# A change to a kernel

A Trainium2 kernel in raw Bass. Each change is traced through the code before it is run; then its result is given, and at the end why.

## The inputs

From the reference program:

~~~python
D_MODEL = 1024
BATCH = 1
SEQ = 256
DEPTH = 2
GRID_W = 64
PLE_DIM = 256
N_EVEN = (DEPTH + 1) // 2
N_ODD = DEPTH // 2
EPS = 1e-6
RWKV_HEADS = 8
RWKV_HEAD_DIM = 64
RWKV_WIDTH = RWKV_HEADS * RWKV_HEAD_DIM
DECAY_RANK = 64
ICLR_RANK = 64
GATE_RANK = 128
RWKV_SHIFT_COLS = 3 * RWKV_WIDTH + DECAY_RANK + ICLR_RANK
RWKV_COLS = RWKV_SHIFT_COLS + GATE_RANK
RWKV_GN_EPS = 64e-5
HYENA_WIDTH = D_MODEL - RWKV_WIDTH
HYENA_COLS = 3 * HYENA_WIDTH
SHORT_CONV = 3
FILTER_EMB = 17
FILTER_HIDDEN = 64
DECAY_MIN = math.log(1e-2) / 1.5
DECAY_MAX = math.log(1e-2) / 0.3
IN_COLS = RWKV_COLS + HYENA_COLS
NA_HEADS = 16
NA_HEAD_DIM = D_MODEL // NA_HEADS
NA_WIN_ROWS_MAX = 8
NA_WIN_COLS = 16
D_FF = 2816
FFN_CONV = 3
CTX_LEN = 256
N_MOD = 9
ROPE_THETA = 10000.0
BLOCK_Q = 128
GQA_HEADS = 6
GQA_KV_HEADS = 2
GQA_HEAD_DIM = 64
GQA_Q = GQA_HEADS * GQA_HEAD_DIM
GQA_KV = GQA_KV_HEADS * GQA_HEAD_DIM
GQA_IN = GQA_Q + 2 * GQA_KV
CONV_DIM = 256
CONV_GROUPS = 4
CONV_WIDTH = 3
def setup_inputs(seed=0):
    out = dict(first_inputs(seed))
    for name, value in second_inputs(seed + 1).items():
        if name != "x":
            out[name + "_2"] = value
    return out
def setup_inputs(seed=0):
    import zlib
    import numpy as np
    out = dict(_drawn_inputs(seed))
    spreads = {}
    factors = {'rwkv_w_up': 4.934,
     'rwkv_a0': 4.645,
     'rwkv_k_k': 8.0,
     'rwkv_k_a': 8.0,
     'rwkv_ln_w': 8.0,
     'rwkv_ln_b': 8.0,
     'hy_f_freq': 3.119,
     'na_norm': 8.0,
     'na_q_g': 8.0,
     'na_k_g': 8.0,
     'na_rpb': 4.855,
     'ffn_norm': 3.578,
     'ffn_conv_b': 3.535,
     'ple_norm': 8.0,
     'ctx_2': 5.774,
     'b_mod_2': 3.608,
     'g_norm_2': 8.0,
     'gqa_g_q_2': 64.0,
     'gqa_g_k_2': 64.0,
     'conv_b_2': 64.0,
     'mla_g_cq_2': 64.0,
     'mla_g_ckv_2': 64.0,
     'mla_w_uq_2': 4.699,
     'mla_g_qn_2': 64.0,
     'mla_g_kn_2': 64.0,
     'mla_g_qr_2': 64.0,
     'mla_g_kr_2': 64.0}
    for name, (base, spread) in spreads.items():
        noise = np.random.default_rng([zlib.crc32(name.encode()), seed]).standard_normal(out[name].shape)
        drawn = base * np.exp(spread * noise) if base else spread * noise
        out[name] = __import__('jax').numpy.asarray(drawn.astype(out[name].dtype))
    for name, factor in factors.items():
        out[name] = (out[name] * factor).astype(out[name].dtype)
    return out
~~~

## The kernel

This version passes the check below. Parts that the changes do not touch are left out, as marked.

~~~python
import math
from collections import namedtuple
import numpy as np
import concourse.bass as bass
from concourse import mybir
F32 = mybir.dt.float32
I32 = mybir.dt.int32
ALU = mybir.AluOpType
ACT = mybir.ActivationFunctionType
AX = mybir.AxisListType
D, L, CTX, DEPTH = 1024, 256, 256, 2
T2 = CTX + L
KT = D // 128
C = 512
RH, HD = 8, 64
CT = C // 128
NG = 2 * CT
# ... lines 18 to 22 left out
FT = D_FF // 128
# ... lines 24 to 50 left out
        self.sem = nc.alloc_semaphore(name)
        self.n = self.planned = 0
    def reserve(self, count):
        base, self.planned = self.planned, self.planned + count * self.step
        return lambda i: base + (i + 1) * self.step
    def on(self, instruction):
        instruction.then_inc(self.sem, self.step)
        self.n += self.step
# ... lines 59 to 62 left out
def area(t, at, *shape):
    n = int(np.prod(shape))
    assert at + n <= t.shape[1], (at, n, t.shape)
    v = t[:, at:at + n]
    if len(shape) == 2:
        v = v.rearrange("p (a b) -> p a b", a=shape[0])
    elif len(shape) == 3:
        v = v.rearrange("p (a b c) -> p a b c", a=shape[0], b=shape[1])
    elif len(shape) == 4:
        v = v.rearrange("p (a b c d) -> p a b c d", a=shape[0], b=shape[1], c=shape[2])
    return v
def build(nc, ins, out):
    te, ve, ac, gp, sp = nc.tensor, nc.vector, nc.scalar, nc.gpsimd, nc.sync
# ... lines 76 to 79 left out
    acc = [nc.alloc_psum_tensor(f"acc{b}", [128, 512], F32) for b in range(4)]
    aux = [nc.alloc_psum_tensor(f"aux{b}", [128, 512], F32) for b in range(4)]
# ... lines 82 to 85 left out
    work = nc.alloc_sbuf_tensor("sb_work", [128, 12800], F32)
# ... lines 87 to 90 left out
    blk64 = nc.alloc_sbuf_tensor("sb_blk64", [128, 128], F32)
# ... lines 92 to 95 left out
    small = nc.alloc_sbuf_tensor("sb_small", [128, 64], F32)
# ... lines 97 to 100 left out
    def cols(name, n=1, at=0):
        return col[:, COL[name] + at:COL[name] + at + n]
    def mm(o, lhsT, rhs, start=True, stop=True):
        return te.matmul(o, lhsT, rhs, start=start, stop=stop, skip_group_check=True)
# ... lines 105 to 112 left out
    acc_free = [signal(f"acc_free{b}") for b in range(4)]
    ones_set, eps_set = signal("ones_set"), signal("eps_set")
    v_step, a_step = signal("vector_step"), signal("scalar_step")
# ... lines 116 to 120 left out
        for _ in range(groups):
# ... lines 122 to 166 left out
        def __init__(self, t0, dst, gain, x_ready, shift=None, extra=None, squares=None, hooked=False):
# ... lines 168 to 195 left out
    def vector_scaled(N):
        ve.wait_ge(rstd_set.sem, N.rstd)
        W = T2 - N.t0
        for k in range(KT):
            for h, a, b in N.halves:
                scaled.on(ve.scalar_tensor_tensor(N.dst[:, k, a - N.t0:b - N.t0], x[:, k, a:b], N.gain(k, h),
                                                  rs_buf[:, 0:W][:, a - N.t0:b - N.t0], ALU.mult, ALU.mult))
    def scalar_norm(N):
        W = T2 - N.t0
# ... lines 205 to 207 left out
        for k in range(0, KT, 2) if not N.hooked else ():
            ac.wait_ge(N.x_ready[k][0].sem, N.x_ready[k][1])
            square_a.on(ac.activation(N.squares[:, k, :], x[:, k, N.t0:T2], ACT.Square))
        ac.preload_act_table_set(NAT_LOG)
        ac.wait_ge(sq_total.sem, N.total(KT - 1))
        a_step.on(ac.activation(rstd, N.bank[:, 0:W], ACT.Ln, scale=1.0 / D, bias=eps_col))
        ac.wait_ge(a_step.sem, a_step.n)
        rstd_set.on(ac.activation(rstd, rstd, ACT.Exp, scale=-0.5))
        if N.shift is None:
            return
        for k in range(KT):
            for i, (h, a, b) in enumerate(N.halves):
                ac.wait_ge(scaled.sem, N.scaled(k * N.n + i))
                y = N.dst[:, k, a - N.t0:b - N.t0]
                shifted.on(ac.activation(y, y, ACT.Identity, bias=N.shift(k, h)))
    def tensor_norm_tile(N, k):
        sq = N.squares[:, k % 2, :] if N.hooked else N.squares[:, k, :]
        te.wait_ge(N.sq[k][0].sem, N.sq[k][1])
        sq_total.on(mm(N.bank[:, 0:T2 - N.t0], ones[:], sq, k == 0, k == KT - 1))
# ... lines 227 to 229 left out
    def scalar_square(N, k):
# ... lines 231 to 233 left out
        square_a.on(ac.activation(N.squares[:, k % 2, :], x[:, k, N.t0:T2], ACT.Square))
# ... lines 235 to 242 left out
    def vector_add_back(groups, t0, t1):
        for k, g in enumerate(groups):
            ve.wait_ge(acc_full.sem, g.done_at)
            acc_free[g.bank].on(ve.tensor_tensor(x[:, k, t0:t1], acc[g.bank][:, 0:t1 - t0], x[:, k, t0:t1], ALU.add))
# ... lines 247 to 267 left out
    mix_norm = Norm(CTX, xv_l, lambda k, h: cols("mix_norm", 1, k), [(x_in, 16)] * KT, extra=(eps_set, 1))
# ... lines 269 to 282 left out
    def tensor_filter(i):
# ... lines 284 to 291 left out
        elif i < 7:
# ... lines 293 to 296 left out
        elif i < 11:
# ... lines 298 to 305 left out
    def vector_filter(i):
        if i < 3:
# ... lines 308 to 311 left out
            v_step.on(ve.tensor_scalar(y, aux[0][0:64, 0:L], cols(f"fb{i + 1}")[0:64], cols("freq")[0:64], ALU.add, ALU.mult))
# ... lines 313 to 326 left out
        elif i < 7:
# ... lines 328 to 330 left out
        elif i < 11:
# ... lines 332 to 336 left out
        elif i == 11:
# ... lines 338 to 346 left out
    def scalar_filter(i):
# ... lines 348 to 350 left out
        elif i == 11:
            ac.wait_ge(filt_ss.sem, filt_ss_at(0))
            a_step.on(ac.activation(f_rn, f_rn, ACT.Ln, bias=eps_col))
            ac.wait_ge(a_step.sem, a_step.n)
            filt_rn.on(ac.activation(f_rn, f_rn, ACT.Exp, scale=-0.5))
    def tensor_idle(n):
        for _ in range(n):
# ... lines 358 to 369 left out
    def vector_mix_in():
        v_step.on(ve.memset(zr[:, :, 0:1], 0.0))
        for n, g in enumerate(mix_groups):
            vector_filter(n)
            ps = acc[g.bank][:, 0:L]
# ... lines 375 to 378 left out
            elif n > 13:
# ... lines 380 to 382 left out
                v_step.on(ve.scalar_tensor_tensor(d[:, 1:L], ps[:, 0:L - 1], cols("short_w", 1, t), d[:, 1:L], ALU.mult, ALU.add))
                ve.wait_ge(v_step.sem, v_step.n)
                acc_free[g.bank].on(ve.scalar_tensor_tensor(d[:, 0:L - 1], ps[:, 1:L], cols("short_w", 1, 24 + t), d[:, 0:L - 1], ALU.mult, ALU.add))
    def scalar_mix_in():
        for n, g in enumerate(mix_groups):
            scalar_filter(n)
            ps = acc[g.bank][:, 0:L]
# ... lines 390 to 393 left out
            elif n == 13:
                acc_free[g.bank].on(ac.activation(gd, ps, ACT.Sigmoid))
            else:
                t = n - 14
                mid_tap.on(ac.activation(uhy[:, t, :], ps, ACT.Identity, scale=cols("short_w", 1, 12 + t), bias=cols("short_b", 1, t)))
# ... lines 399 to 405 left out
    def tensor_hyena(other):
        other.to(2)
# ... lines 408 to 413 left out
        other.to(4)
        te.wait_ge(ctx_in.sem, 32)
        te.wait_ge(hy_tm.sem, hy_tm_at(1))
        for n in range(8):
# ... lines 418 to 424 left out
            if n in HY_FILL:
                other.to(HY_FILL[n])
        te.wait_ge(hy_prod.sem, hy_prod_at(0))
        for ct in range(4):
# ... lines 429 to 432 left out
        other.to(14)
    def vector_hyena(other):
# ... lines 435 to 437 left out
        other.to(8)
# ... lines 439 to 443 left out
        other.to(10)
# ... lines 445 to 449 left out
        other.to(12)
        ve.wait_ge(filt_rn.sem, filt_rn_at(0))
        for ct in range(4):
            ve.wait_ge(hy_inv.sem, hy_inv_at(ct))
            v_step.on(ve.tensor_scalar(h_row, s_fm[:, ct, :], cols("hy_bias", 1, ct), None, ALU.mult))
# ... lines 455 to 458 left out
        other.to(14)
    def scalar_hyena(other):
        other.to(2)
# ... lines 462 to 464 left out
        other.to(4)
        for n in range(8):
            ac.wait_ge(hy_dft.sem, hy_dft_at(n))
            hy_spec.on(ac.copy(spec[:, n // 2, n % 2, :], aux[n % 4][:]))
            if n in HY_FILL:
                other.to(HY_FILL[n])
    sw, aa, gg = area(work, 0, NG, L), area(work, 2048, NG, L), area(work, 4096, CT, L)
    up, gup = area(work, 5120, 2, C), area(work, 6144, C)
    wad, gd2 = area(work, 6656, 2, L), area(work, 7168, L)
    gd_moved, wad_set, wad_tanh = signal("gate_input_moved"), signal("lora_input_set"), signal("lora_tanh_set")
    gd_moved_at, wad_set_at, wad_tanh_at = gd_moved.reserve(1), wad_set.reserve(2), wad_tanh.reserve(1)
# ... lines 476 to 482 stand in the diff
        up_in.on(gp.dma_start(up[64:128], ins["rwkv_a_up"][0].rearrange("d r c -> r d c")))
        up_in.on(gp.dma_start(gup, ins["rwkv_g_up"][0]))
    def vector_lora():
        ve.wait_ge(zr_copied.sem, zr_at(12))
        for d in range(2):
            v_step.on(ve.tensor_tensor(wad[:, d, :], zr[:, 24 + d, 0:L], zr[:, 24 + d, 1:L + 1], ALU.subtract))
            ve.wait_ge(v_step.sem, v_step.n)
            wad_set.on(ve.scalar_tensor_tensor(wad[:, d, :], wad[:, d, :], cols("mu", 1, 24 + d), zr[:, 24 + d, 1:L + 1], ALU.mult, ALU.add))
    def scalar_gate_input():
        ac.wait_ge(filt_ready.sem, filt_ready_at(3))
# ... lines 493 to 514 stand in the diff
            ct, d = divmod(n, 2)
            if n >= 2:
                te.wait_ge(lora_read.sem, lora_read_at(n - 2))
            mm(aux[2 * (n % 2)][:, 0:L], up[0:64, d, 128 * ct:128 * ct + 128], wad[0:64, d, :])
# ... lines 519 to 529 stand in the diff
    sil, pick = area(work, 12416, KT, 32), area(work, 12672, 2, 2)
    side = rope[:, 2, 384:512]
    bonus, ya = area(work, 0, CT, L), area(work, 1024, CT, L)
    st_next, tc = area(work, 2048, 2, 2, CH), area(work, 2304, 2, 2, CH)
    BA = 26 * (L + 1) + 4 * L
# ... lines 535 to 542 left out
    omka = small[:, 8:16]
    b0, b1 = acc[0], acc[1]
    scan_banks = [acc_free[b].planned for b in range(2)]
    sil_set, pick_set = signal("condition_silu_set"), signal("partial_picker_set")
    sil_at, pick_at = sil_set.reserve(1), pick_set.reserve(1)
    NP = CT
    pd_cum, pd_key, pd_kksq = signal("decay_summed"), signal("key_mixed"), signal("key_squared")
    pd_cum_at, pd_key_at, pd_kksq_at = (s.reserve(NP) for s in (pd_cum, pd_key, pd_kksq))
    pd_norm, pd_clamp, pd_unit = signal("key_norm"), signal("key_norm_clamped"), signal("key_unit")
    pd_norm_at, pd_clamp_at, pd_unit_at = (s.reserve(NP) for s in (pd_norm, pd_clamp, pd_unit))
    pd_rk, pd_bonus, pd_bread, pd_ready = signal("bonus_product"), signal("bonus_summed"), signal("bonus_read"), signal("scan_operands_ready")
    pd_rk_at, pd_bonus_at, pd_bread_at, pd_ready_at = (s.reserve(NP) for s in (pd_rk, pd_bonus, pd_bread, pd_ready))
# ... lines 555 to 588 left out
    def vector_scan_setup():
        v_step.on(ve.memset(reset, 1.0))
        ve.wait_ge(v_step.sem, v_step.n)
        for c in range(L // CH):
            v_step.on(ve.memset(reset[:, CH * c:CH * c + 1], 0.0))
# ... lines 594 to 602 stand in the diff
            ve.wait_ge(v_step.sem, v_step.n)
# ... lines 604 to 609 stand in the diff
        ve.wait_ge(v_step.sem, v_step.n)
# ... lines 611 to 633 stand in the diff
        ve.wait_ge(v_step.sem, v_step.n)
        v_step.on(ve.tensor_tensor(kr[:, :, 0, :], kk, dm, ALU.mult))
        v_step.on(ve.tensor_tensor(t1, aa2, di, ALU.mult))
        ve.wait_ge(v_step.sem, v_step.n)
        pd_ready.on(ve.tensor_tensor(kk, kk, t1, ALU.mult))
        yield
        ve.wait_ge(pd_bonus.sem, pd_bonus_at(p))
        pd_bread.on(ve.tensor_tensor(t0, b1[:].rearrange("p (g t) -> p g t", g=2), v_, ALU.mult))
        ve.wait_ge(pd_bread.sem, pd_bread.n)
# ... lines 643 to 664 stand in the diff
    def tensor_prepare(p):
        yield
# ... lines 667 to 679 stand in the diff
    mod_row, mod_cols = signal("modulation_row_copied"), signal("modulation_columns")
    mod_row_at, mod_cols_at = mod_row.reserve(36), mod_cols.reserve(36)
    mod_rows = (rs_buf, rope[:, 3, :])
    def sync_modulation():
        for l, b, blk in mod_blocks:
            wv = ins["w_mod_2"][l].rearrange("(k p) n -> p k n", p=128)
            sync_load(blk, [(slots[blk.slot][:, :].rearrange("p (k n) -> p k n", k=KT), wv[:, :, b * 512:b * 512 + 512])])
    def tensor_modulation():
        def columns(j):
            g, row = mod_blocks[j][2].groups[0], mod_rows[j % 2]
            te.wait_ge(mod_row.sem, mod_row_at(j))
            for c in range(2):
                ins_ = mm(acc[g.bank][:, 4 * c:4 * c + 4], row[:, 128 * c:128 * c + 128], area(work, 12672, 4))
# ... lines 693 to 695 left out
        for j, (l, b, blk) in enumerate(mod_blocks):
# ... lines 697 to 701 left out
            for q in range(8):
                k, t = 2 * (q // 4) + q % 2, q % 4
                mm(acc[g.bank][32 * t:32 * t + 32, 0:256], sil[:, k, :], w[:, k, 256 * (t // 2):256 * (t // 2) + 256], q < 4, False)
            yield
            if j:
                columns(j - 1)
            for q in range(8):
                k, t = 4 + 2 * (q // 4) + q % 2, q % 4
                ins_ = mm(acc[g.bank][32 * t:32 * t + 32, 0:256], sil[:, k, :], w[:, k, 256 * (t // 2):256 * (t // 2) + 256], False, q >= 4)
            acc_full.on(ins_)
            yield
        columns(35)
        yield
    def scalar_modulation():
        for j, (l, b, blk) in enumerate(mod_blocks):
            g = blk.groups[0]
            yield
            ac.wait_ge(acc_full.sem, g.done_at)
            mod_row.on(ac.copy(mod_rows[j % 2][:, 0:256], acc[g.bank][:, 0:256]))
            yield
        yield
    def vector_modulation():
        def add(j):
# ... lines 725 to 727 left out
            acc_free[g.bank].on(ve.tensor_tensor(
                mod[:, at:at + 4, :].rearrange("p (n c) s -> p c n s", n=2), acc[g.bank][:, 0:8].rearrange("p (c n s) -> p c n s", c=2, n=2),
                cols("b_mod", 4, at).rearrange("p (n c) -> p c n", n=2).unsqueeze(3).to_broadcast([128, 2, 2, 2]), ALU.add))
        for j in range(36):
            yield
            if j:
                add(j - 1)
            yield
        add(35)
        yield
    class Fill:
        def __init__(self, steps):
            self.steps, self.taken = steps, 0
        def to(self, count):
            while self.taken < count:
                self.taken += 1
                next(self.steps, None)
    MOD_STEPS, MOD_EARLY = 36 * 2 + 1, 16
    def fill_at(p, point):
        return min(MOD_STEPS, MOD_EARLY + 14 * p + point * 14 // 18)
    def tensor_scan(p, other, ahead):
# ... lines 749 to 751 left out
        for src, at, sig in ((kk, 0, sc_bk), (k_, 2, sc_mk)):
# ... lines 753 to 761 left out
        for n, (src, bank) in enumerate(((v_, b0), (None, b1), (kk, aux[0]), (k_, aux[1]))):
# ... lines 763 to 770 left out
        other.to(fill_at(p, 2))
        te.wait_ge(sc_xt.sem, sc_xt_at(p))
        te.wait_ge(sc_tm.sem, sc_tm_at(4 * p))
        for u, hp, g, tt in UNITS:
            for par in range(2):
                ins_ = mm(b0[half(par), 64 * u:64 * u + 64], xt[half(par), u, :], ident[half(par), half(par)])
        sc_xit.on(ins_)
        other.to(fill_at(p, 4))
        for lv in range(1, 6):
# ... lines 780 to 786 left out
            if lv == 1:
                te.wait_ge(sc_tm.sem, sc_tm_at(4 * p + 1))
                te.wait_ge(sc_mn.sem, sc_mn_at(p))
                for u, hp, g, tt in UNITS:
                    for par in range(2):
                        ins_ = mm(b1[half(par), 64 * u:64 * u + 64], mn[half(par), u, 0:64], by_v[half(par), 2 * g + tt, half(hp)])
                sc_mv.on(ins_)
            next(ahead, None)
            other.to(fill_at(p, 3 + 2 * lv))
# ... lines 796 to 809 left out
            other.to(fill_at(p, 4 + 2 * lv))
        for _ in ahead:
            pass
        te.wait_ge(sc_xu.sem, sc_xu_at(5 * p + 4))
        te.wait_ge(sc_rhs.sem, sc_rhs_at(p))
        if p + 1 < NP:
            te.wait_ge(pd_clamp.sem, pd_clamp_at(p + 1))
            te.wait_ge(pd_bread.sem, pd_bread_at(p + 1))
        for u, hp, g, tt in UNITS:
            w = 128 * (2 * g + tt)
            for par in range(2):
                ins_ = mm((b0, b1)[hp][half(par), w:w + 128], xt[half(par), u, :], rhs[half(par), u, :])
# ... lines 822 to 836 left out
        other.to(fill_at(p, 15))
        te.wait_ge(sc_uwv.sem, sc_uwv_at(p))
        te.wait_ge(sc_uwa.sem, sc_uwa_at(p))
        for g in range(2):
            for tt in range(2):
# ... lines 842 to 845 left out
                for hp in range(2):
                    par = 1 - tt
                    ins_ = mm((b0, b1)[par][half(hp), 64 * g:64 * g + 64], uw[half(par), 4 * hp + q, 64:128], by_b[half(par), q, half(hp)])
# ... lines 849 to 858 left out
        other.to(fill_at(p, 16))
        te.wait_ge(sc_tc.sem, sc_tc_at(p))
        for c in range(2, 4):
            te.wait_ge(sc_st.sem, sc_st_at(3 * p + c - 2))
            for g in range(2):
                for first in (True, False):
                    for hp in range(2):
                        prev = gd_[half(hp), g, 0, :] if c == 2 else st_next[half(hp), 0, g, :]
                        lhs = tc[half(hp), c - 2, g, :] if first else ident[half(hp), half(hp)]
                        w = 128 * (c - 2) + 64 * g
                        ins_ = mm(aux[3][half(hp), w:w + 64], lhs, prev, first, not first)
            sc_ch.on(ins_)
            other.to(fill_at(p, 15 + c))
        te.wait_ge(sc_rt.sem, sc_rt_at(p))
        te.wait_ge(sc_st.sem, sc_st_at(3 * p + 2))
        for c in range(1, 4):
            tt, par = divmod(c, 2)
            for g in range(2):
                for hp in range(2):
                    w = 64 * (2 * g + tt)
                    st = gd_[half(hp), g, 0, :] if c == 1 else st_next[half(hp), c - 2, g, :]
                    ins_ = mm(aux[par][half(hp), w:w + 64], st, rt[half(hp), g, CH * c:CH * c + CH], False, True)
        sc_h.on(ins_)
    def scalar_scan(p, other, ahead):
        ac.wait_ge(pd_ready.sem, pd_ready_at(p))
        if p:
            ac.wait_ge(sc_out.sem, sc_out_at(p - 1))
        a_step.on(ac.copy(dd, dd_next))
        sc_kept.on(ac.copy(rho, kr[:, :, 1, :]))
        ac.wait_ge(sc_turn.sem, sc_turn_at(4 * p))
        sc_tm.on(ac.copy(by_v, quads(b0[:])))
        ac.wait_ge(sc_turn.sem, sc_turn_at(4 * p + 1))
        a_step.on(ac.copy(rhs[:, 0:4, 64:128], quads(b1[:])[:, :, 0:64]))
        sc_tm.on(ac.copy(rhs[:, 4:8, 64:128], quads(b1[:])[:, :, 64:128]))
# ... lines 893 to 896 left out
        other.to(fill_at(p, 4))
        for lv in range(1, 6):
            ac.wait_ge(sc_p.sem, sc_p_at(5 * p + lv - 1))
            sc_pk.on(ac.copy(pk, blocks(aux[2][:])))
            if lv == 1:
                ac.wait_ge(sc_mv.sem, sc_mv_at(p))
                sc_rhs.on(ac.copy(rhs[:, :, 0:64], blocks(b1[:])))
            next(ahead, None)
            other.to(fill_at(p, 3 + 2 * lv))
        for _ in ahead:
            pass
        ac.wait_ge(sc_uw.sem, sc_uw_at(2 * p + 1))
        sc_uwa.on(ac.activation(uw[:, 4:8, :], quads(b1[:]), ACT.Copy, scale=-1.0))
        other.to(fill_at(p, 15))
        ac.wait_ge(sc_s.sem, sc_s_at(p))
        a_step.on(ac.copy(tc[:, 0], b1[:, 0:128].rearrange("p (g t) -> p g t", g=2)))
        sc_tc.on(ac.copy(tc[:, 1], b0[:, 0:128].rearrange("p (g t) -> p g t", g=2)))
        other.to(fill_at(p, 18))
        ac.wait_ge(sc_h.sem, sc_h_at(p))
        yp = ya[:, p, :].rearrange("p (a b t) -> p a b t", a=2, b=2)
        for par in range(2):
            (sc_fwd if par else a_step).on(ac.copy(yp[:, :, par, :], quads(aux[par][:, 0:256])[:, 0:2, :]))
    def vector_scan(p, other, ahead):
# ... lines 920 to 931 left out
        other.to(fill_at(p, 2))
        ve.wait_ge(sc_xit.sem, sc_xit_at(p))
        sc_xi.on(ve.tensor_copy(xi, blocks(b0[:])))
        other.to(fill_at(p, 4))
        for lv in range(1, 6):
# ... lines 937 to 940 left out
            next(ahead, None)
# ... lines 942 to 949 left out
            other.to(fill_at(p, 4 + 2 * lv))
        for _ in ahead:
            pass
        ve.wait_ge(sc_uw.sem, sc_uw_at(2 * p))
        sc_uwv.on(ve.tensor_scalar(uw[:, 0:4, :], quads(b0[:]), -1.0, None, ALU.mult))
        ve.wait_ge(sc_s.sem, sc_s_at(p))
        ends = chunks(dd)[:, :, :, CH - 1]
# ... lines 957 to 961 left out
        for par in range(2):
            (sc_rt if par else v_step).on(
                ve.tensor_tensor(chunks(rt)[:, :, par::2, :], chunks(rho)[:, :, par::2, :],
                                 quads(aux[par][:, 256:512]).rearrange("p (g a) t -> p g a t", g=2), ALU.add))
        other.to(fill_at(p, 16))
        for c in range(2, 4):
            ve.wait_ge(sc_ch.sem, sc_ch_at(2 * p + c - 2))
            for g in range(2):
                w = 128 * (c - 2) + 64 * g
                (sc_st if g else v_step).on(
                    ve.scalar_tensor_tensor(st_next[:, c - 2, g, :], aux[3][:, w:w + 64], dd[:, g, CH * c - 1:CH * c], gd_[:, g, c - 1, :], ALU.mult, ALU.add))
        other.to(fill_at(p, 18))
        ve.wait_ge(sc_fwd.sem, sc_fwd_at(p))
        yp = ya[:, p, :].rearrange("p (a b t) -> p a b t", a=2, b=2)
# ... lines 976 to 1002 stand in the diff
    def gpsimd_rope():
        gp.wait_ge(sc_out.sem, sc_out_at(NP - 1))
        g = mod_blocks[-1][2].groups[0]
        gp.wait_ge(acc_free[g.bank].sem, g.freed_at)
        rope_in.on(gp.dma_start(rope[:, :, 0:L], ins["c_rope"]))
    yc, gn_rs = (area(work, SCR + CT * L * n, CT, L) for n in range(2))
    gn_sum, gn_cent = signal("head_sum"), signal("head_centred")
    gn_sq, gn_var, gn_rstd, ya_ready = signal("head_squared"), signal("head_variance"), signal("head_rstd"), signal("rwkv_out_ready")
    gn_sum_at, gn_cent_at, gn_sq_at, gn_var_at, gn_rstd_at, ya_ready_at = (
        s.reserve(CT) for s in (gn_sum, gn_cent, gn_sq, gn_var, gn_rstd, ya_ready))
# ... lines 1013 to 1017 left out
    def tensor_mix_out():
        w = [k_tiles(blk.slot, 0, KT, 512) for blk, *_ in mix_out]
        def project(n, half_):
            for k in range(4 * (1 - half_), 4 * (1 - half_) + 4):
                c = 128 * (n % 4)
                ins_ = mm(acc[n // 2][:, L * (n % 2):L * (n % 2) + L], w[n // 4](k, c, c + 128),
                          yb[:, k - 4, :] if k >= 4 else ya[:, k, :], k == 4 and n % 2 == 0, k == 3)
            return ins_
        for blk, *_ in mix_out:
# ... lines 1027 to 1029 left out
        for n in range(8):
            if n == 2:
                te.wait_ge(sc_out.sem, sc_out_at(NP - 1))
                for ct in range(CT):
                    gn_sum.on(mm(aux[ct][:, 0:L], blk64[:], ya[:, ct, :]))
            if n in (4, 6):
                te.wait_ge(acc_free[n // 2].sem, mo_banks[n // 2])
            if n == 5:
                for ct in range(CT):
                    te.wait_ge(gn_sq.sem, gn_sq_at(ct))
                    gn_var.on(mm(aux[ct][:, L:2 * L], blk64[:], yc[:, ct, :]))
            project(n, 0)
        te.wait_ge(ya_ready.sem, ya_ready_at(CT - 1))
# ... lines 1043 to 1046 left out
    def vector_mix_out():
        for m in range(4):
            ve.wait_ge(acc_full.sem, mix_out[m // 2][0].groups[m % 2])
            xs = x[:, 2 * m:2 * m + 2, CTX:T2]
            mo_x.on(ve.tensor_tensor(xs, area(acc[m], 0, 2, L), xs, ALU.add))
    def vector_group_norm():
        ve.wait_ge(sc_out.sem, sc_out.n)
        ve.wait_ge(v_step.sem, v_step.n)
        for ct in range(CT):
            ve.wait_ge(gn_sum.sem, gn_sum_at(ct))
            gn_cent.on(ve.scalar_tensor_tensor(ya[:, ct, :], aux[ct][:, 0:L], -1.0 / HD, ya[:, ct, :], ALU.mult, ALU.add))
        for n in range(4):
            for ct in range(CT):
# ... lines 1060 to 1063 left out
                elif n == 1:
                    ve.wait_ge(v_step.sem, v_step.n - 3)
                    v_step.on(ve.tensor_scalar(y, y, cols("ln_w", 1, ct), cols("ln_b", 1, ct), ALU.mult, ALU.add))
                elif n == 2:
                    ve.wait_ge(v_step.sem, v_step.n - 3)
                    v_step.on(ve.tensor_tensor(y, y, bonus[:, ct, :], ALU.add))
                else:
                    ve.wait_ge(v_step.sem, v_step.n - 3 + ct)
                    ya_ready.on(ve.tensor_tensor(y, y, gg[:, ct, :], ALU.mult))
    def scalar_group_norm():
        for ct in range(CT):
            ac.wait_ge(gn_cent.sem, gn_cent_at(ct))
            gn_sq.on(ac.activation(yc[:, ct, :], ya[:, ct, :], ACT.Square))
        for ct in range(CT):
            ac.wait_ge(gn_var.sem, gn_var_at(ct))
            a_step.on(ac.activation(gn_rs[:, ct, :], aux[ct][:, L:2 * L], ACT.Ln, scale=1.0 / HD, bias=gn_eps))
            ac.wait_ge(a_step.sem, a_step.n)
            gn_rstd.on(ac.activation(gn_rs[:, ct, :], gn_rs[:, ct, :], ACT.Exp, scale=-0.5))
    def pair_plan():
        return [block(4, loads=2) for _ in range(FT // 2)]
# ... lines 1084 to 1112 left out
    bank_a, bank_b, bank_c, bank_d, bank_e = acc[0], acc[1], acc[2], acc[3], aux[0]
    class Fast:
        def __init__(self, t0, up=True, hid_at=None):
            self.t0 = t0
            W = self.W = T2 - t0
# ... lines 1118 to 1121 left out
            self.up = [stream(loads=2) for _ in range(FH)] if up else []
            self.down = [stream() for _ in range(KT)]
# ... lines 1124 to 1126 left out
            for i in range(self.start, n):
                for q in FIRST_PRODUCTS if i == 0 else PRODUCTS:
                    if (i < FT and q == 4 and i % 2) or (i >= FT and q in PRODUCTS[-2:]):
                        self.done[i, q] = (acc_full, next(ends))
# ... lines 1131 to 1164 left out
    def tensor_fast(F, norm_ready=None, following=None):
        for i in range(F.start, F.n):
            up, j, first = i < FT, i - F.start, i == F.start
# ... lines 1168 to 1171 left out
            t1, t2, t4 = F.sum_x if up else F.sum_h
            b11, t3, b21, b22 = F.activations(i)
            kt = 4 if up else FH
            operands = {1: (a11, b11), 2: (a12, b21), 3: (s4, b22), 4: (a22, t4), 5: (s1, t1), 6: (s2, t2), 7: (s3, t3)}
            banks = {1: bank_a, 2: bank_a, 3: bank_e, 4: bank_c, 5: bank_d, 6: bank_b, 7: bank_c}
            for q in FIRST_PRODUCTS if i == 0 else PRODUCTS:
# ... lines 1178 to 1181 left out
                if q == 1 and first and not up:
                    for b in range(4):
                        te.wait_ge(acc_free[b].sem, F.banks[b])
                elif q == 1 and not first and i <= FT:
                    te.wait_ge(st_g1.sem, F.g1(i - 1))
                elif q == 1 and not first:
                    te.wait_ge(st_x.sem, F.x(4 * (i - FT - 1) + 2))
                elif q == 2:
                    te.wait_ge(st_u.sem, F.u(j))
                elif q == 3 and not first:
                    te.wait_ge(st_c12.sem, F.c12(j - 1))
                elif q == 4:
                    te.wait_ge(st_v.sem, F.v(j))
                elif q == 5 and not first:
                    te.wait_ge(st_d.sem, F.d(j - 1))
                elif q == 6 and not first:
                    te.wait_ge(st_b.sem, F.b(j - 1))
                elif q == 7 and not first:
# ... lines 1200 to 1204 left out
                for k in range(kt):
# ... lines 1206 to 1208 left out
                    elif i == FT and q == 1:
# ... lines 1210 to 1222 left out
    def scalar_fast(F, following=None):
        u, v, g1, g2 = F.temps
        for i in range(F.start, F.n):
# ... lines 1226 to 1229 left out
            elif j >= 2:
# ... lines 1231 to 1237 left out
            elif i > FT and following is not None:
# ... lines 1239 to 1243 left out
    def vector_weight_sums(F, i, which):
        a11, a12, a21, a22 = F.weights(i)
        s1, s2, s4 = sum_up if i < FT else sum_down
        for n in which:
# ... lines 1248 to 1255 left out
            to, one, other, op = ((s1, a21, a22, ALU.add), (s2, s1, a11, ALU.subtract),
                                  (a21, a11, a21, ALU.subtract), (s4, a12, s2, ALU.subtract))[n]
            st_s.on(ve.tensor_tensor(to, one, other, op))
    def vector_activation_sums(F, i):
        b11, b12, b21, b22 = F.activations(i)
        t1, t2, t4 = F.sum_x if i < FT else F.sum_h
        st_t.on(ve.tensor_tensor(t1, b12, b11, ALU.subtract))
        ve.wait_ge(st_t.sem, st_t.n)
        st_t.on(ve.tensor_tensor(t2, b22, t1, ALU.subtract))
# ... lines 1265 to 1267 left out
    def vector_fast(F, gate_of=None):
        def add_back(k, t, tile):
            xs = x[:, k, F.t0 + F.H * t:F.t0 + F.H * t + F.H]
# ... lines 1271 to 1453 left out
    def tensor_heads(Hn, i):
        for j, what in each(Hn, i):
            raw, sq, rs, ps, dk, W = head_views(Hn, j)
            _, a, _, blk, rot, _ = Hn.items[j]
# ... lines 1458 to 1466 left out
    def vector_heads(Hn, i):
        for j, what in each(Hn, i):
            raw, sq, rs, ps, dk, W = head_views(Hn, j)
            _, a, gain, _, rot, ready = Hn.items[j]
# ... lines 1471 to 1486 left out
    def scalar_heads(Hn, i):
        for j, what in each(Hn, i):
            raw, sq, rs, ps, dk, W = head_views(Hn, j)
            a = Hn.items[j][1]
            if what == "norm":
# ... lines 1492 to 1495 left out
                ac.wait_ge(a_step.sem, a_step.n)
# ... lines 1497 to 1693 left out
        def __init__(self, l, j, t0, x_ready, extra=None, squares=None, hooked=False):
# ... lines 1695 to 1807 left out
    def tensor_mixing(M):
# ... lines 1809 to 1850 left out
        for i, g in enumerate(M.uq.groups):
            te.wait_ge(acc_free[g.bank].sem, g.free_at)
            for t in range(3):
                if i == 0:
                    te.wait_ge(lat_done.sem, M.lat_done(t))
                ins_ = mm(acc[g.bank][:, 0:T2 - M.q0], wq(t, 128 * i, 128 * i + 128), mx_lr[:, t, M.q0:], t == 0, t == 2)
# ... lines 1857 to 1860 left out
        for i, g in enumerate(M.ukv.groups):
# ... lines 1862 to 1869 left out
            for t, (lhsT, rhs) in enumerate(rows):
                ins_ = mm(acc[g.bank][:] if i < 3 else acc[g.bank][:, 0:384], lhsT, rhs, t == 0, t == 1)
# ... lines 1872 to 1875 left out
        def scores_from(u):
# ... lines 1877 to 1885 left out
            p, gi, _ = M.units[u]
            _, tiles, W, _ = M.tiles[gi]
            heads = [head_of(M, 2 * p + hp)[0] for hp in range(2)]
            for i, t in enumerate(tiles):
                for part in range(len(heads[0])):
                    for v, operands in zip(units, heads):
                        q, k = operands[part]
                        ins_ = mm(acc[v % 4][:, W * i:W * i + W], q[:, 128 * t:128 * t + 128], k[:, 0:W], part == 0, part == len(operands) - 1)
# ... lines 1894 to 1909 left out
        for u in range(M.n):
            p, gi, hp = M.units[u]
            _, tiles, W, _ = M.tiles[gi]
# ... lines 1913 to 1934 left out
    def scalar_mixing(M):
        scalar_norm(M.norm)
        for n, g in enumerate(M.groups[0:17]):
            a, ps = M.span(n), acc[g.bank]
            w = T2 - a
            ac.wait_ge(acc_full.sem, g.done_at)
            if n < 3:
                for hp in range(2):
                    h = 2 * n + hp
                    r = slice(64 * (h // 3), 64 * (h // 3) + 64)
                    (acc_free[g.bank] if hp else a_step).on(ac.copy(mx_q[r, h % 3, a:], ps[64 * hp:64 * hp + 64, 0:w]))
            elif n == 3:
                acc_free[g.bank].on(ac.copy(mx_k[:, 0, :], ps[:]))
            elif n == 4:
                acc_free[g.bank].on(ac.copy(mx_q[:, 8, :], ps[:]))
            elif n < 11:
                acc_free[g.bank].on(ac.copy(mx_sc[:, n - 5, a:], ps[:, 0:w]))
            elif n < 16:
# ... lines 1953 to 1957 left out
        for i, (n0, nn, width, gname) in enumerate(LATENTS):
# ... lines 1959 to 1961 left out
            a_step.on(ac.activation(rs, ps, ACT.Ln, scale=1.0 / width, bias=eps_col))
            ac.wait_ge(a_step.sem, a_step.n)
            lat_rstd.on(ac.activation(rs, rs, ACT.Exp, scale=-0.5))
        g = M.groups[17]
        ac.wait_ge(acc_full.sem, g.done_at)
        acc_free[g.bank].on(ac.copy(mx_k[:, 4, :], acc[g.bank][:]))
        for i, g in enumerate(M.uq.groups):
            ac.wait_ge(acc_full.sem, g.done_at)
            acc_free[g.bank].on(ac.copy(mx_q[:, 3 + i, M.q0:], acc[g.bank][:, 0:T2 - M.q0]))
            scalar_heads(M.mla, i)
        for i, g in enumerate(M.ukv.groups):
            if i < 3:
                ac.wait_ge(acc_full.sem, g.done_at)
                acc_free[g.bank].on(ac.copy(mx_k[:, 1 + i, :], acc[g.bank][:]))
            scalar_heads(M.mla, 5 + i)
        for s in range(M.n + 2):
            if s < M.n:
                p, gi, hp = M.units[s]
                _, tiles, W, _ = M.tiles[gi]
                scale = head_of(M, 2 * p + hp)[3]
# ... lines 1982 to 1984 left out
                for i in range(len(tiles)):
                    ins_ = ac.activation(mx_e[:, s % 4, W * i:W * i + W], acc[s % 4][:, W * i:W * i + W], ACT.Exp,
                                         bias=mx_st[:, s % 4, 2 + i:3 + i], scale=scale, accum_out=mx_st[:, s % 4, 4 + i:5 + i])
                    (at_exp if i == len(tiles) - 1 else a_step).on(ins_)
            if s >= 2:
                u = s - 2
                p, gi, hp = M.units[u]
                _, tiles, W, at = M.tiles[gi]
# ... lines 1993 to 2002 left out
    def vector_mixing(M):
# ... lines 2004 to 2015 left out
        for t in range(2):
            cw = lambda tap_: cols("conv_w", 1, 6 * l + 2 * tap_ + t)
            for a, b in ((0, CTX), (CTX, T2)) if M.need_ctx else ((CTX, T2),):
                y = mx_sc[:, 4 + t, a:b]
                v_step.on(ve.tensor_scalar(y, u[:, t, a:b], cw(1), cols("conv_b", 1, 2 * l + t), ALU.mult, ALU.add))
# ... lines 2021 to 2033 left out
        for i, (n0, nn, width, gname) in enumerate(LATENTS):
            a = M.span(11 + n0)
            ve.wait_ge(lat_rstd.sem, M.lat_rstd(i))
            for t in range(nn):
                y = mx_lr[:, n0 + t, a:]
                lat_done.on(ve.scalar_tensor_tensor(y, y, cols(gname, 1, nn * l + t), (lat_rs2 if i else rs_buf)[:, a:], ALU.mult, ALU.mult))
        for i in range(5):
            vector_heads(M.mla, i)
        for i, g in enumerate(M.ukv.groups):
            vector_heads(M.mla, 5 + i)
            if i >= 3:
                ve.wait_ge(acc_full.sem, g.done_at)
                acc_free[g.bank].on(ve.tensor_copy(mx_vt[:, i - 3, 128:512], acc[g.bank][:, 0:384]))
        for s in range(M.n + 1):
            if s < M.n:
                p, gi, hp = M.units[s]
                _, tiles, W, _ = M.tiles[gi]
                n, st = len(tiles), mx_st[:, s % 4, :]
                ve.wait_ge(at_sc.sem, M.sc(s))
                v_step.on(ve.tensor_reduce(st[:, 0:n], area(acc[s % 4], 0, n, W), AX.X, ALU.max))
                ve.wait_ge(v_step.sem, v_step.n)
                at_neg.on(ve.tensor_scalar(st[:, 2:2 + n], st[:, 0:n], -head_of(M, 2 * p + hp)[3], None, ALU.mult))
            if s:
                u = s - 1
                _, tiles, W, _ = M.tiles[M.units[u][1]]
# ... lines 2059 to 2116 left out
            gpsimd_heads(M.gqa)
            gpsimd_heads(M.mla)
    def tensor_program():
        te.wait_ge(ones_set.sem, 1)
        tensor_idle(22)
# ... lines 2122 to 2129 stand in the diff
        tensor_neighbours(near)
        tensor_conv_ffn(ffn1)
        tensor_ple(ple1)
        tensor_half_ffn(half00, mix0.norm)
        tensor_mixing(mix0)
# ... lines 2135 to 2138 left out
    def scalar_program():
        x_in.on(ac.dma_start(x[:, :, CTX:T2], ins["xT"].rearrange("(k p) t -> p k t", p=128)))
        for dst, src in ((col[:], ins["cols"]), (ident[:], ins["c_ident"]), (blk64[:], ins["c_blk64"]), (headm[:], ins["c_headm"])):
            const_in.on(ac.dma_start(dst, src))
        scalar_norm(mix_norm)
        ac.wait_ge(const_in.sem, 64)
        sil_set.on(ac.activation(sil[:, :, 0:2], cols("cond", 16).rearrange("p (k s) -> p k s", s=2), ACT.Silu))
        scalar_mix_in()
# ... lines 2147 to 2154 stand in the diff
        scalar_neighbours(near)
        scalar_conv_ffn(ffn1)
        scalar_ple(ple1)
        scalar_half_ffn(half00, mix0.norm)
        scalar_mixing(mix0)
# ... lines 2160 to 2163 left out
    def vector_program():
# ... lines 2165 to 2172 left out
        fill = Fill(vector_modulation())
        vector_hyena(fill)
        vector_recurrence(fill)
# ... lines 2176 to 2195 left out
def tables():
# ... lines 2197 to 2199 left out
    blk64 = (i[:, None] // 64 == i[None, :] // 64).astype(f)
# ... lines 2201 to 2235 left out
    before, upto = (s < tt).astype(f), (s <= tt).astype(f)
# ... lines 2237 to 2241 left out
    return {"c_ident": ident, "c_blk64": blk64, "c_headm": headm, "c_rope": rope, "c_feats": feats,
            "c_decay": decay, "c_dft": dft, "c_masks": masks, "c_colmask": colmask}
def pack_columns(a):
# ... lines 2245 to 2262 left out
    put("k_k", both(a["rwkv_k_k"][0]))
    put("k_a", both(a["rwkv_k_a"][0]))
    put("r_k", both(a["rwkv_r_k"][0].reshape(-1)))
# ... lines 2266 to 2299 left out
def layout(inputs):
    a = {k: np.asarray(v) for k, v in inputs.items()}
    arrays = {n: a[n] for n in DIRECT}
    arrays["cols"] = pack_columns(a)
# ... lines 2304 to 2325 left out
~~~

## The check

Each version is built for the chip and then run in the instruction-level simulator with its race detector on. The run must end, and the outputs must be finite and agree with the reference within bounds. A version can fail by a data race, a semaphore race, a deadlock, NaN or inf, wrong values, a read of memory that it has not written, or a refusal by the build. The simulator fills memory that was never written with NaN and refuses most reads of bytes that still belong to an earlier tile. The race detector takes semaphore waits and drains, with what follows from them, as order. Queue order serves between TensorE's matmuls and transposes, except in the row-tile case below; on another engine it does not order a compute instruction's write after an earlier compute instruction's read, whatever the distance. It also counts as data races, when nothing orders them, two engines on one PSUM bank and 32-partition quadrant, reads included; two matmuls from different row tiles of one tiling mode into one bank and quadrant; and two Pool instructions in which different Q7 cores both read or both write the same 16 partitions, the cores being counted from each operand's start partition. A wait on an engine's compute instruction covers its earlier compute instructions. Most reads of SBUF or PSUM bytes last written under another tensor's name are refused, padding included.

## Change 1, to the kernel above

~~~diff
--- before.py
+++ after.py
@@ -476,7 +476,7 @@
     lora, lora_read = signal("lora_summed"), signal("lora_read")
     lora_at, lora_read_at = lora.reserve(NG), lora_read.reserve(NG)
     gate, gate_read = signal("gate_summed"), signal("gate_read")
-    gate_at, gate_read_at = gate.reserve(CT), gate_read.reserve(CT)
+    gate_at, gate_read_at = gate.reserve(2), gate_read.reserve(2)
     def gpsimd_rwkv_up():
         gp.wait_ge(filt_ready.sem, filt_ready_at(3))
         up_in.on(gp.dma_start(up[0:64], ins["rwkv_w_up"][0].rearrange("d r c -> r d c")))
@@ -493,22 +493,29 @@
         g = mix_groups[13]
         ac.wait_ge(acc_free[g.bank].sem, g.freed_at)
         gd_moved.on(ac.copy(gd2, gd))
-    def scalar_lora(other):
+    def scalar_lora(other, first):
         ac.wait_ge(wad_set.sem, wad_set_at(1))
         wad_tanh.on(ac.activation(wad[0:64], wad[0:64], ACT.Tanh))
         other.to(14)
+        for b in range(2):
+            ac.wait_ge(gate.sem, gate_at(b))
+            gate_read.on(ac.copy(gg[:, 2 * b:2 * b + 2, :], area(acc[b], 0, 2, L)))
         for n in range(NG):
             g = CT * (n % 2) + n // 2
             ac.wait_ge(lora.sem, lora_at(n))
             a_step.on(ac.activation(sw[:, g, :], aux[2 * (n % 2)][:, 0:L], ACT.Sigmoid, bias=cols("w0", 1, g)))
             lora_read.on(ac.activation(aa[:, g, :], aux[2 * (n % 2) + 1][:, 0:L], ACT.Sigmoid, bias=cols("a0", 1, g)))
+            if n == 3:
+                next(first)
         other.to(MOD_EARLY)
-        for ct in range(CT):
-            ac.wait_ge(gate.sem, gate_at(ct))
-            gate_read.on(ac.copy(gg[:, ct, :], aux[ct][:, 0:L]))
-    def tensor_lora(other):
+    def tensor_lora(other, first):
         te.wait_ge(up_in.sem, 48)
         te.wait_ge(gd_moved.sem, gd_moved_at(0))
+        for b in range(2):
+            te.wait_ge(acc_free[b].sem, scan_banks[b])
+            for ct in (2 * b, 2 * b + 1):
+                ins_ = mm(acc[b][:, L * (ct % 2):L * (ct % 2) + L], gup[:, 128 * ct:128 * ct + 128], gd2, ct % 2 == 0)
+            gate.on(ins_)
         te.wait_ge(wad_tanh.sem, wad_tanh_at(0))
         te.wait_ge(hy_out.sem, hy_out_at(3))
         for n in range(NG):
@@ -519,11 +526,12 @@
             lora.on(mm(aux[2 * (n % 2) + 1][:, 0:L], up[64:128, d, 128 * ct:128 * ct + 128], wad[64:128, d, :]))
             if n == 3:
                 other.to(MOD_EARLY)
-        te.wait_ge(lora_read.sem, lora_read_at(NG - 1))
-        for ct in range(CT):
-            gate.on(mm(aux[ct][:, 0:L], gup[:, 128 * ct:128 * ct + 128], gd2))
+            elif n == 5:
+                te.wait_ge(gate_read.sem, gate_read_at(1))
+                next(first)
+                next(first)
     SCR = 5120
-    r_, k_, v_, kk, t0, t1, dm, di, dd_next = (area(work, SCR + 2 * L * n, 2, L) for n in range(9))
+    r_, k_, v_, kk, t0, t1, dm, di, dd_next = (area(work, SCR + 2 * L * n, 2, L) for n in (2, 5, 8, 4, 6, 7, 0, 1, 3))
     kr = area(work, 9728, 2, 2, L)
     dd, rho = area(work, 10752, 2, L), area(work, 11264, 2, L)
     reset = area(work, 11776, L)
@@ -594,9 +602,9 @@
         v_step.on(ve.tensor_scalar(omka, cols("k_a", NG), -1.0, 1.0, ALU.mult, ALU.add))
         ve.wait_ge(v_step.sem, v_step.n)
         ve.wait_ge(msk_in.sem, 32)
-        ve.wait_ge(gate.sem, gate_at(CT - 1))
     def vector_prepare(p):
         sw2, aa2 = sw[:, p::CT, :], aa[:, p::CT, :]
+        q, u = (t0, t1) if p else (dd, rho)
         def shifted_mix(dst, base):
             z = zr[:, base + p:base + p + CT + 1:CT, :]
             v_step.on(ve.tensor_tensor(dst, z[:, :, 0:L], z[:, :, 1:L + 1], ALU.subtract))
@@ -604,6 +612,8 @@
             for g in range(2):
                 ins_ = ve.scalar_tensor_tensor(dst[:, g, :], dst[:, g, :], cols("mu", 1, base + CT * g + p), z[:, g, 1:L + 1], ALU.mult, ALU.add)
                 (pd_key if base == 8 and g else v_step).on(ins_)
+        if p == 0:
+            shifted_mix(k_, 8)
         ve.wait_ge(lora_read.sem, lora_read_at(2 * p + 1))
         for g in range(2):
             v_step.on(ve.tensor_tensor_scan(t0[:, g, :], reset, sw2[:, g, :], 0.0, ALU.mult, ALU.add))
@@ -611,23 +621,25 @@
         pd_cum.on(ve.tensor_tensor(t1, t0, sw2, ALU.subtract))
         if p:
             ve.wait_ge(sc_turn.sem, sc_turn_at(4 * p - 1))
-        shifted_mix(k_, 8)
+            shifted_mix(k_, 8)
+        else:
+            ve.wait_ge(gate.sem, gate_at(1))
         yield
         shifted_mix(r_, 0)
         shifted_mix(v_, 16)
         yield
         ve.wait_ge(pd_norm.sem, pd_norm_at(p))
-        pd_clamp.on(ve.tensor_scalar(t1.rearrange("p g t -> p (g t)"), b0[:], 1e-24, None, ALU.max))
-        v_step.on(ve.tensor_scalar(t0, aa2, cols("k_a", 1, p), omka[:, p:p + 1], ALU.mult, ALU.add))
+        pd_clamp.on(ve.tensor_scalar(u.rearrange("p g t -> p (g t)"), b0[:], 1e-24, None, ALU.max))
+        v_step.on(ve.tensor_scalar(q, aa2, cols("k_a", 1, p), omka[:, p:p + 1], ALU.mult, ALU.add))
         ve.wait_ge(v_step.sem, v_step.n)
-        v_step.on(ve.tensor_tensor(k_, k_, t0, ALU.mult))
+        v_step.on(ve.tensor_tensor(k_, k_, q, ALU.mult))
         ve.wait_ge(v_step.sem, v_step.n)
-        pd_rk.on(ve.scalar_tensor_tensor(t0, r_, cols("r_k", 1, p), k_, ALU.mult, ALU.mult))
+        pd_rk.on(ve.scalar_tensor_tensor(q, r_, cols("r_k", 1, p), k_, ALU.mult, ALU.mult))
         yield
         ve.wait_ge(pd_unit.sem, pd_unit_at(p))
         if p:
             ve.wait_ge(sc_kept.sem, sc_kept_at(p - 1))
-        v_step.on(ve.tensor_tensor(kk, kk, t1, ALU.mult))
+        v_step.on(ve.tensor_tensor(kk, kk, u, ALU.mult))
         v_step.on(ve.tensor_tensor(kr[:, :, 1, :], r_, dd_next, ALU.mult))
         ve.wait_ge(pd_rk.sem, pd_rk.n)
         v_step.on(ve.tensor_tensor(k_, k_, di, ALU.mult))
@@ -643,22 +655,29 @@
         v_step.on(ve.tensor_tensor(bonus[:, p, :], t0[:, 0, :], t0[:, 1, ::-1], ALU.add))
         yield
     def scalar_prepare(p):
+        q, u = (t0, t1) if p else (dd, rho)
+        def key():
+            ac.wait_ge(pd_key.sem, pd_key_at(p))
+            ac.wait_ge(a_step.sem, a_step.n)
+            a_step.on(ac.activation(kk, k_, ACT.Copy, scale=cols("k_k", 1, p)))
+            pd_kksq.on(ac.activation(q, k_, ACT.Square, scale=cols("k_k", 1, p)))
+        if p == 0:
+            key()
+            yield
         ac.wait_ge(pd_cum.sem, pd_cum_at(p))
         if p:
             ac.wait_ge(sc_kept.sem, sc_kept_at(p - 1))
         a_step.on(ac.activation(dm, t1, ACT.Exp, scale=-DECAY_C))
         a_step.on(ac.activation(di, t0, ACT.Exp, scale=DECAY_C))
         a_step.on(ac.activation(dd_next, t0, ACT.Exp, scale=-DECAY_C))
-        ac.wait_ge(pd_key.sem, pd_key_at(p))
-        ac.wait_ge(a_step.sem, a_step.n)
-        a_step.on(ac.activation(kk, k_, ACT.Copy, scale=cols("k_k", 1, p)))
-        pd_kksq.on(ac.activation(t0, k_, ACT.Square, scale=cols("k_k", 1, p)))
+        if p:
+            key()
         yield
         yield
         ac.wait_ge(pd_clamp.sem, pd_clamp_at(p))
-        a_step.on(ac.activation(t1, t1, ACT.Ln))
+        a_step.on(ac.activation(u, u, ACT.Ln))
         ac.wait_ge(a_step.sem, a_step.n)
-        pd_unit.on(ac.activation(t1, t1, ACT.Exp, scale=-0.5))
+        pd_unit.on(ac.activation(u, u, ACT.Exp, scale=-0.5))
         yield
         yield
         yield
@@ -667,13 +686,14 @@
         te.wait_ge(pd_kksq.sem, pd_kksq_at(p))
         if p:
             te.wait_ge(sc_xi.sem, sc_xi_at(5 * (p - 1)))
-        pd_norm.on(mm(b0[:], blk64[:], t0.rearrange("p g t -> p (g t)")))
+        q = t0 if p else dd
+        pd_norm.on(mm(b0[:], blk64[:], q.rearrange("p g t -> p (g t)")))
         yield
         yield
         te.wait_ge(pd_rk.sem, pd_rk_at(p))
         if p:
             te.wait_ge(sc_rhs.sem, sc_rhs_at(p - 1))
-        pd_bonus.on(mm(b1[:], blk64[:], t0.rearrange("p g t -> p (g t)")))
+        pd_bonus.on(mm(b1[:], blk64[:], q.rearrange("p g t -> p (g t)")))
         yield
         yield
     mod_blocks = [(q // 2, 2 * turn + q % 2, block(1, banks=(2, 3))) for turn in range(9) for q in range(4)]
@@ -976,27 +996,24 @@
         for par in range(2):
             o = yp[:, ::-1, 1 - par, ::-1]
             (sc_out if par else v_step).on(ve.tensor_tensor(o, quads(aux[par][:, 0:256])[:, 2:4, :], o, ALU.add))
-    def tensor_recurrence(other):
-        te.wait_ge(gate_read.sem, gate_read_at(CT - 1))
-        for b in range(2):
-            te.wait_ge(acc_free[b].sem, scan_banks[b])
-        for _ in tensor_prepare(0):
+    def tensor_recurrence(other, first):
+        for _ in first:
             pass
         for p in range(NP):
             tensor_scan(p, other, tensor_prepare(p + 1) if p + 1 < NP else iter(()))
         other.to(MOD_STEPS)
-    def scalar_recurrence(other):
+    def scalar_recurrence(other, first):
         ac.preload_act_table_set(NAT_LOG)
-        for _ in scalar_prepare(0):
+        for _ in first:
             pass
         for p in range(NP):
             scalar_scan(p, other, scalar_prepare(p + 1) if p + 1 < NP else iter(()))
         other.to(MOD_STEPS)
     def vector_recurrence(other):
-        other.to(MOD_EARLY)
         vector_scan_setup()
-        for _ in vector_prepare(0):
-            pass
+        for n, _ in enumerate(vector_prepare(0)):
+            if n == 1:
+                other.to(MOD_EARLY)
         for p in range(NP):
             vector_scan(p, other, vector_prepare(p + 1) if p + 1 < NP else iter(()))
         other.to(MOD_STEPS)
@@ -2122,8 +2139,9 @@
         tensor_mix_in()
         fill = Fill(tensor_modulation())
         tensor_hyena(fill)
-        tensor_lora(fill)
-        tensor_recurrence(fill)
+        first = tensor_prepare(0)
+        tensor_lora(fill, first)
+        tensor_recurrence(fill, first)
         tensor_mix_out()
         tensor_conv_ffn(ffn0)
         tensor_ple(ple0)
@@ -2147,8 +2165,9 @@
         scalar_gate_input()
         fill = Fill(scalar_modulation())
         scalar_hyena(fill)
-        scalar_lora(fill)
-        scalar_recurrence(fill)
+        first = scalar_prepare(0)
+        scalar_lora(fill, first)
+        scalar_recurrence(fill, first)
         scalar_group_norm()
         scalar_conv_ffn(ffn0)
         scalar_ple(ple0)
~~~

### Trace

1. Hunks in order.
 - `gate`/`gate_read` reserve 2 instead of CT=4.
 - `scalar_lora`: two gate copies `acc[b]` -> `gg` come before the lora loop, and `next(first)` comes at n=3.
 - `tensor_lora`: gate matmuls move to `acc[0]`, `acc[1]` ahead of the lora loop; at n=5 there is a wait on `gate_read` and two `next(first)`.
 - Nine scratch slots in `work` are permuted.
 - `vector_scan_setup` loses its gate wait.
 - `vector_prepare`: `q, u = (t0, t1) if p else (dd, rho)`; for p=0 the k mix comes first, and a gate wait comes before the first yield.
 - `scalar_prepare`: `key()` goes first for p=0, with one extra yield; `q`, `u` are used.
 - `tensor_prepare`: both blk64 sums read `q`.
 - The tensor and scalar recurrences take `first`, the tensor one loses its gate_read and `acc_free` waits, and vector's `to(MOD_EARLY)` moves to the second yield of prepare 0.
 - The tensor and scalar program functions build and pass `first`.

2. Gate in PSUM. Tensor waits `acc_free[b].sem, scan_banks[b]`, then writes columns 0:256 with start true and 256:512 with `ct % 2 == 0` false. The Trainium skill's PSUM page says a first matmul clears the written-bits of the whole bank, and a later one without that flag overwrites where the bit is clear. So the second half overwrites and nothing stale is added. One `gate.on(ins_)` per bank gives 2 increments, matching `reserve(2)`. Scalar waits gate_at(0)=1 and gate_at(1)=2; `area(acc[b], 0, 2, L)` is 512 of 512 columns. Each bank is read only after its own matmuls, so there is no bank conflict. The next tensor write to acc[0] is pd_norm, behind `te.wait_ge(gate_read.sem, gate_read_at(1))`. Closed.

3. `gg` occupies 4096..5120 and is now written without the hy_out order. Could vector's last hyena operands live there? The areas of `s_fm`, `uhy` and `h_row` are in lines left out; this is undecided and not counted. The later read of `gg` in `vector_group_norm` follows gate_read(1) -> tensor -> sc_* waits, so it is ordered.

4. Slots, in floats: dm 5120, di 5632 (on `up`), r_ 6144 (on `gup`), dd_next 6656 (on `wad`), kk 7168 (on `gd2`), k_ 7680, t0 8192, t1 8704, v_ 9216, ending at 9728 where `kr` starts.
 - kk: scalar writes it at n=3, after its own wait on gate_at(1), so the `gd2` reads are done.
 - r_: vector writes it after `ve.wait_ge(gate.sem, gate_at(1))`, so the `gup` reads are done.
 - dm, di, dd_next: scalar writes them after the full loop, having waited lora_at(7), so the reads of `up` and `wad` are done.
 - yc (5120..6144) and gn_rs (6144..7168) now lie over dm, di, r_, dd_next, whose reads are by vector, and by scalar itself for dd_next; gn_cent from vector comes after them.
 All close.

5. Deadlock, first trips. Tensor lora n=0..3 needs lora_read up to index 1; scalar serves those. At tensor n=3, `other.to(16)`: step 15 is block 7, whose bank add(5) freed in vector's `to(14)`; step 16 runs columns(6) on the row scalar copied in its `to(14)`. At tensor n=5 the first `next` reaches the bare `yield`; the second waits pd_kksq(0). Scalar issues that after n=3 once vector's pd_key arrives; vector needs only its hyena, its setup and msk_in (issuer left out). Vector's `to(16)` comes after two yields and needs columns(6), already issued. Last trips n=6 and 7 need lora_read(4) and (5); scalar has passed `next(first)` and continues. No cycle appears in the printed lines.

6. `vector_prepare(0)`: lora_read_at(1) covers sw/aa groups 0 and 4, exactly `sw[:, 0::4]`. t0 is written by the scans and t1 by `pd_cum`. Scalar reads both in its exps before pd_unit; vector rewrites t1 (`aa2*di`) and t0 (`pd_bread`) only after waiting pd_unit(0). Ordered.

7. `u = rho` for p=0. Vector writes it at pd_clamp, scalar does Ln, waits a_step, does Exp and increments pd_unit; vector then reads it in `kk*u`. Scalar's `sc_kept.on(ac.copy(rho, kr[:, :, 1, :]))` waits pd_ready(0), a later vector instruction. Ordered.

8. `q = dd` for p=0. The accesses in sequence are:
 - scalar Square writes dd, then pd_kksq;
 - tensor pd_norm reads dd;
 - vector writes dd (`aa2*k_a`) after pd_norm, multiplies k_ by it after a v_step wait, waits v_step again, and writes dd at pd_rk;
 - tensor waits pd_rk and reads dd: `pd_bonus.on(mm(b1[:], blk64[:], q.rearrange(...)))`.
 The next writer is scalar in `scalar_scan(0)`: `a_step.on(ac.copy(dd, dd_next))`. Is that copy behind pd_bonus?

9. Its waits: `ac.wait_ge(pd_ready.sem, pd_ready_at(p))`, with value 1, while the `if p:` wait on sc_out is skipped at p=0. pd_ready comes from vector's `kk*t1`. Vector's waits up to it are lora_read(1), gate(1), pd_norm(0), pd_unit(0), its own pd_rk and v_step, and the modulation `to(16)`. `ve.wait_ge(pd_bonus.sem, pd_bonus_at(p))` stands after pd_ready and a yield.

10. Does scalar get the order by another route? Its earlier waits in `scalar_prepare(0)` are pd_key, pd_cum and pd_clamp (vector, before pd_rk) and its own a_step; the last three yields of `scalar_prepare(0)` wait for nothing, and `for _ in first: pass` runs directly into `scalar_scan(0)`. The last tensor event that reaches scalar is pd_norm or a lora or modulation matmul, all issued before pd_bonus. No chain from pd_bonus to the copy exists. Before the change pd_bonus read t0, whose next writer, pd_bread, waits pd_bonus; with dd that protection is absent.

11. For p=1..3, `q = t0`. The dd copy at p waits sc_out(p-1), and t0 is next rewritten after pd_bonus. The fault is confined to p=0: dd, floats 10752..11264 of `work`, TensorE read against ScalarE write. The Trainium skill's overview says the engines are independent and synchronise only through semaphores, so vector's usual slowness gives no order.

12. Ranking. The unordered read and write of dd at p=0 follows from printed lines and exists on every schedule. The hidden hyena areas under `gg` are only possible, and would be the same class. No deadlock, count mismatch or never-written read was found. The forecast is a data race between the pd_bonus matmul reading dd and `ac.copy(dd, dd_next)`.

Verdict before the run: it fails with a data race (chance of passing: 5 in 100).

### Result

The version failed with a data race.

~~~text
RaceCondition: Single-core race (core 0)
WRITE(sb_work) without proper synchronization with prior op READ(sb_work) which is PE instruction #473, but this WRITE is only synchronized with PE instructions through #472.
Prior Instruction I-1189 :  PE Matmult wait:S[bonus_product]>=1 out=[dt.float32@acc1_set:[[512, 128], [1, 512]]] in=[dt.float32@sb_work_set+10752:[[12800, 128], [1, 512]], dt.float32@sb_blk64_set:[[128, 128], [1, 128]]] start_tensor_calc=True stop_tensor_calc=True tile_size=(128, 128) tile_position=(0, 0)  update:S[bonus_summed]++1
Current Instruction I-13033 : ACT TensorCopy wait:S[scan_operands_ready]>=1 out=[dt.float32@sb_work_set+10752:[[12800, 128], [1, 512]]] in=[dt.float32@sb_work_set+6656:[[12800, 128], [1, 512]]]  update:S[scalar_step]++1
~~~

## Trying a fix

Steps 8 to 10 found this fault. The READ is I-1189, PE #473, the `bonus_product`-gated matmul reading `dd` at +10752. The WRITE is I-13033, `ac.copy(dd, dd_next)`, gated by `scan_operands_ready` and ordered only through #472. The copy must wait for `pd_bonus` at p=0.

~~~diff
--- before.py
+++ after.py
@@ -904,4 +904,6 @@
         if p:
             ac.wait_ge(sc_out.sem, sc_out_at(p - 1))
+        else:
+            ac.wait_ge(pd_bonus.sem, pd_bonus_at(p))
         a_step.on(ac.copy(dd, dd_next))
         sc_kept.on(ac.copy(rho, kr[:, :, 1, :]))
~~~

The wait for `pd_bonus` at count 1 puts the copy behind the last TensorE read of `dd`. That matmul needs only `pd_rk` from VectorE and no step of `scalar_scan(0)`, so no cycle arises. No increment is added, and the next one comes later on the same engine. `rho` is already ordered by `pd_ready`. The remaining risk is a second fault hidden later, where the permuted slots meet left-out lines. Chance of passing: 87 in 100.

The patched version passed the check.

The run confirms that the race is gone and that the check finds no second fault; the patched version was not run on a chip. The patch cures the fault at p=0. It gives up the overlap of that copy, and of the ScalarE instructions queued behind it, with the bonus sum. "The copy must wait for `pd_bonus`" is too narrow: VectorE could instead wait for `pd_bonus` before `pd_ready.on(ve.tensor_tensor(kk, kk, t1, ALU.mult))`, which would hold back more.

## Why change 1 failed

The deciding rule, that engines are ordered only through semaphores, comes from the Trainium skill's overview. Before the change the bonus sum read `t0`, whose next writer, `pd_bread`, stands behind VectorE's wait on `pd_bonus`. A chip has the same hazard: if the copy lands before the matmul has read `dd`, the bonus is wrong. Whether the timing would ever allow that was not tried.

The trace in hindsight. Steps 8 to 10 decided it, and they hold. Step 11 is right that later pairs are protected through `t0`. Recounted, the slot offsets of step 4 and the gate counts of step 2 hold. The patched version differs from the failing one by the added wait only, so its pass settles for the simulator the doubt of step 3 about hidden areas under `gg`, and bears out steps 5, 6 and 7. Steps 3 and 5 touched left-out lines (`s_fm`, `uhy`, `h_row`; the issuer of `msk_in`) and said so.

To carry over. When a change moves a temporary into a buffer that another engine later overwrites, look for a wait that puts that overwrite after the last cross-engine read; a wait on a semaphore whose increment is not itself ordered after that read does not cover it.
